# Filler matmuls on the tensor engine around the router of the second layer and the start of the expert phase

A Trainium2 kernel in raw Bass, reviewed for correctness before it was run.

## The reference

~~~python
import math
import jax
import jax.numpy as jnp
from jax import lax
import numpy as np
D_MODEL = 1024
BATCH = 1
SEQ = 256
DEPTH = 2
GRID_W = 64
CTX_LEN = 256
HEAD_DIM = 64
ATTN_SCALE = HEAD_DIM ** -0.5
BLOCK = 128
N_MIX_HEADS = D_MODEL // HEAD_DIM
A_HEADS = N_MIX_HEADS // 2
A_KV_HEADS = A_HEADS // 4
A_WINDOW = 128
B_HEADS = N_MIX_HEADS - A_HEADS
NA_KH_MAX = 8
NA_KW = 16
NA_QCOLS = 16
NA_KCOLS = 32
C_HEADS = D_MODEL // (2 * HEAD_DIM)
C_VDIM = 2 * HEAD_DIM
ROPE_THETA = 10000.0
ROPE_AXIS_DIM = HEAD_DIM // 2
FF_DIM = 256 * math.ceil(8 * D_MODEL / (3 * 256))
N_EXPERTS = 8
TOP_K = 2
EXPERT_FF = 7 * D_MODEL // 2
LN_EPS = 1e-5
N_EVEN = (DEPTH + 1) // 2
N_ODD = DEPTH // 2
DN_ALPHA = (2 * DEPTH) ** 0.25
DN_BETA = (8 * DEPTH) ** -0.25
MASK_VALUE = -1e30
A_Q = A_HEADS * HEAD_DIM
A_KV = A_KV_HEADS * HEAD_DIM
B_W = B_HEADS * HEAD_DIM
AB_SPLITS = [A_Q, A_Q + A_KV, A_Q + 2 * A_KV, A_Q + 2 * A_KV + B_W, A_Q + 2 * A_KV + 2 * B_W]
AB_IN = A_Q + 2 * A_KV + 3 * B_W
AB_OUT = A_Q + B_W
C_QK = C_HEADS * 2 * HEAD_DIM
C_OUT = C_HEADS * C_VDIM
C_IN = 2 * C_QK + C_OUT
kernel_name = 'hybrid_diffusion_trunk'
def _layernorm(x, g, b):
    xf = x.astype(jnp.float32)
    mu = jnp.mean(xf, axis=-1, keepdims=True)
    var = jnp.mean(jnp.square(xf - mu), axis=-1, keepdims=True)
    y = (xf - mu) * lax.rsqrt(var + LN_EPS) * g.astype(jnp.float32) + b.astype(jnp.float32)
    return y.astype(x.dtype)
def _rms_norm(x, g):
    xf = x.astype(jnp.float32)
    y = xf * lax.rsqrt(jnp.mean(jnp.square(xf), axis=-1, keepdims=True) + LN_EPS) * g.astype(jnp.float32)
    return y.astype(x.dtype)
def _rope_tables(n):
    t = jnp.arange(n, dtype=jnp.int32)
    row = (t // GRID_W).astype(jnp.float32)
    col = (t % GRID_W).astype(jnp.float32)
    inv = ROPE_THETA ** (-jnp.arange(0, ROPE_AXIS_DIM, 2, dtype=jnp.float32) / ROPE_AXIS_DIM)
    ar = row[:, None] * inv[None, :]
    ac = col[:, None] * inv[None, :]
    ang = jnp.concatenate([ar, ar, ac, ac], axis=-1)
    return jnp.cos(ang), jnp.sin(ang)
def _rope2d(x, cos, sin):
    x1, x2, x3, x4 = jnp.split(x, 4, axis=-1)
    rot = jnp.concatenate([-x2, x1, -x4, x3], axis=-1)
    shape = (1, cos.shape[0]) + (1,) * (x.ndim - 3) + (HEAD_DIM,)
    return (x * cos.reshape(shape) + rot * sin.reshape(shape)).astype(x.dtype)
def _window_gqa(q, k, v, kc, vc, sink):
    B, N, HA, Dh = q.shape
    KV = k.shape[2]
    G = HA // KV
    NB = N // BLOCK
    C = kc.shape[1]
    L = 3 * BLOCK
    qb = q.reshape(B, NB, BLOCK, KV, G, Dh)
    def band(t):
        tp = jnp.pad(t, ((0, 0), (BLOCK, BLOCK), (0, 0), (0, 0))).reshape(B, NB + 2, BLOCK, KV, Dh)
        return jnp.concatenate([tp[:, :-2], tp[:, 1:-1], tp[:, 2:]], axis=2)
    kb, vb = band(k), band(v)
    s_loc = jnp.einsum('bnqkgd,bnskd->bnkgqs', qb, kb, preferred_element_type=jnp.float32) * ATTN_SCALE
    qi = jnp.arange(BLOCK)[:, None]
    si = jnp.arange(L)[None, :]
    kpos = jnp.arange(NB)[:, None, None] * BLOCK - BLOCK + si[None]
    valid = (jnp.abs(si - BLOCK - qi) <= A_WINDOW)[None] & (kpos >= 0) & (kpos < N)
    s_loc = jnp.where(valid[None, :, None, None], s_loc, MASK_VALUE)
    s_ctx = jnp.einsum('bnqkgd,bckd->bnkgqc', qb, kc, preferred_element_type=jnp.float32) * ATTN_SCALE
    s_sink = jnp.broadcast_to(sink.reshape(KV, G, 1, 1).astype(jnp.float32), s_loc.shape[:-1] + (1,))
    p = jax.nn.softmax(jnp.concatenate([s_loc, s_ctx, s_sink], axis=-1), axis=-1).astype(v.dtype)
    o = (jnp.einsum('bnkgqs,bnskd->bnqkgd', p[..., :L], vb)
         + jnp.einsum('bnkgqc,bckd->bnqkgd', p[..., L:L + C], vc))
    return o.reshape(B, N, HA, Dh)
def _ctx_gqa(q, k, v, sink):
    B, C, HA, Dh = q.shape
    KV = k.shape[2]
    G = HA // KV
    qg = q.reshape(B, C, KV, G, Dh)
    s = jnp.einsum('bqkgd,bskd->bkgqs', qg, k, preferred_element_type=jnp.float32) * ATTN_SCALE
    s_sink = jnp.broadcast_to(sink.reshape(KV, G, 1, 1).astype(jnp.float32), s.shape[:-1] + (1,))
    p = jax.nn.softmax(jnp.concatenate([s, s_sink], axis=-1), axis=-1)[..., :C].astype(v.dtype)
    return jnp.einsum('bkgqs,bskd->bqkgd', p, v).reshape(B, C, HA, Dh)
def _ctx_mha(q, k, v):
    s = jnp.einsum('bqhd,bshd->bhqs', q, k, preferred_element_type=jnp.float32) * ATTN_SCALE
    p = jax.nn.softmax(s, axis=-1).astype(v.dtype)
    return jnp.einsum('bhqs,bshd->bqhd', p, v)
def _neighbourhood_attn(q, k, v, kc, vc, rpb, rows):
    B, N, H, Dh = q.shape
    KH = min(NA_KH_MAX, rows)
    NCB = GRID_W // NA_QCOLS
    S = KH * NA_KCOLS
    r = jnp.arange(rows)
    rs = jnp.clip(r - KH // 2, 0, rows - KH)
    key_rows = rs[:, None] + jnp.arange(KH)[None, :]
    qcols = jnp.arange(GRID_W).reshape(NCB, NA_QCOLS)
    kc0 = jnp.clip(jnp.arange(NCB) * NA_QCOLS - NA_KW // 2, 0, GRID_W - NA_KCOLS)
    key_cols = kc0[:, None] + jnp.arange(NA_KCOLS)[None, :]
    idx = (key_rows[:, None, :, None] * GRID_W + key_cols[None, :, None, :]).reshape(rows, NCB, S)
    kg = k[:, idx]
    vg = v[:, idx]
    qb = q.reshape(B, rows, NCB, NA_QCOLS, H, Dh)
    s = jnp.einsum('brjqhd,brjshd->brjhqs', qb, kg, preferred_element_type=jnp.float32) * ATTN_SCALE
    cs = jnp.clip(qcols - NA_KW // 2, 0, GRID_W - NA_KW)
    col_ok = (key_cols[:, None, :] >= cs[:, :, None]) & (key_cols[:, None, :] < cs[:, :, None] + NA_KW)
    mask = jnp.broadcast_to(col_ok[:, :, None, :], (NCB, NA_QCOLS, KH, NA_KCOLS)).reshape(NCB, NA_QCOLS, S)
    dr = key_rows - r[:, None]
    dc = key_cols[:, None, :] - qcols[:, :, None]
    dr_i = dr + NA_KH_MAX - 1
    dc_i = jnp.clip(dc + NA_KW - 1, 0, 2 * NA_KW - 2)
    bias = rpb[:, dr_i[:, None, None, :, None], dc_i[None, :, :, None, :]]
    bias = jnp.transpose(bias, (1, 2, 0, 3, 4, 5)).reshape(rows, NCB, H, NA_QCOLS, S).astype(jnp.float32)
    s = jnp.where(mask[None, None, :, None], s + bias[None], MASK_VALUE)
    s_ctx = jnp.einsum('brjqhd,bchd->brjhqc', qb, kc, preferred_element_type=jnp.float32) * ATTN_SCALE
    p = jax.nn.softmax(jnp.concatenate([s, s_ctx], axis=-1), axis=-1).astype(v.dtype)
    o = (jnp.einsum('brjhqs,brjshd->brjqhd', p[..., :S], vg)
         + jnp.einsum('brjhqc,bchd->brjqhd', p[..., S:], vc))
    return o.reshape(B, N, H, Dh)
def _mixer_ab(hx, hc, w_in, w_out, sink, rpb, cos, sin, with_ctx):
    B, N, _ = hx.shape
    rows = N // GRID_W
    def proj(h):
        T = h.shape[1]
        qa, ka, va, qb, kb, vb = jnp.split(h @ w_in, AB_SPLITS, axis=-1)
        return (qa.reshape(B, T, A_HEADS, HEAD_DIM), ka.reshape(B, T, A_KV_HEADS, HEAD_DIM),
                va.reshape(B, T, A_KV_HEADS, HEAD_DIM), qb.reshape(B, T, B_HEADS, HEAD_DIM),
                kb.reshape(B, T, B_HEADS, HEAD_DIM), vb.reshape(B, T, B_HEADS, HEAD_DIM))
    qa, ka, va, qb, kb, vb = proj(hx)
    qa_c, ka_c, va_c, qb_c, kb_c, vb_c = proj(hc)
    qa = _rope2d(qa, cos, sin)
    ka = _rope2d(ka, cos, sin)
    oa = _window_gqa(qa, ka, va, ka_c, va_c, sink)
    ob = _neighbourhood_attn(qb, kb, vb, kb_c, vb_c, rpb, rows)
    yx = jnp.concatenate([oa.reshape(B, N, A_Q), ob.reshape(B, N, B_W)], axis=-1) @ w_out
    if not with_ctx:
        return yx, None
    C = hc.shape[1]
    oa_c = _ctx_gqa(qa_c, ka_c, va_c, sink)
    ob_c = _ctx_mha(qb_c, kb_c, vb_c)
    yc = jnp.concatenate([oa_c.reshape(B, C, A_Q), ob_c.reshape(B, C, B_W)], axis=-1) @ w_out
    return yx, yc
def _diff_attn_block(q, k_all, v_all, lam):
    s = jnp.einsum('bqhid,bshid->bhiqs', q, k_all, preferred_element_type=jnp.float32) * ATTN_SCALE
    p = jax.nn.softmax(s, axis=-1)
    a = (p[:, :, 0] - lam * p[:, :, 1]).astype(v_all.dtype)
    return jnp.einsum('bhqs,bshe->bqhe', a, v_all)
def _mixer_c(hx, hc, w_in, w_out, lam_p, subln, lam_init, cos, sin, with_ctx):
    B, N, _ = hx.shape
    C = hc.shape[1]
    lp = lam_p.astype(jnp.float32)
    lam = jnp.exp(jnp.sum(lp[0] * lp[1])) - jnp.exp(jnp.sum(lp[2] * lp[3])) + lam_init
    def proj(h):
        T = h.shape[1]
        q, k, v = jnp.split(h @ w_in, [C_QK, 2 * C_QK], axis=-1)
        return (q.reshape(B, T, C_HEADS, 2, HEAD_DIM), k.reshape(B, T, C_HEADS, 2, HEAD_DIM),
                v.reshape(B, T, C_HEADS, C_VDIM))
    def finish(o, T):
        o = _rms_norm(o, subln) * (1.0 - lam_init)
        return o.reshape(B, T, C_OUT) @ w_out
    qx, kx, vx = proj(hx)
    qc, kc, vc = proj(hc)
    qx = _rope2d(qx, cos, sin)
    kx = _rope2d(kx, cos, sin)
    k_all = jnp.concatenate([kx, kc], axis=1)
    v_all = jnp.concatenate([vx, vc], axis=1)
    NB = N // BLOCK
    qblocks = jnp.moveaxis(qx.reshape(B, NB, BLOCK, C_HEADS, 2, HEAD_DIM), 1, 0)
    def one_block(qb):
        return _diff_attn_block(qb, k_all, v_all, lam)
    o = lax.map(one_block, qblocks)
    o = jnp.moveaxis(o, 0, 1).reshape(B, N, C_HEADS, C_VDIM)
    yx = finish(o, N)
    if not with_ctx:
        return yx, None
    yc = finish(_diff_attn_block(qc, kc, vc, lam), C)
    return yx, yc
def _swiglu(h, w_up, w_down):
    g, u = jnp.split(h @ w_up, 2, axis=-1)
    return (jax.nn.silu(g) * u) @ w_down
def _moe(h, w_router, w_up, w_down):
    B, T, D = h.shape
    hf = h.reshape(B * T, D)
    logits = (hf @ w_router).astype(jnp.float32)
    top_val, top_idx = lax.top_k(logits, TOP_K)
    top_w = jax.nn.softmax(top_val, axis=-1)
    gates = jnp.sum(jax.nn.one_hot(top_idx, N_EXPERTS, dtype=jnp.float32) * top_w[..., None], axis=1)
    gates = gates.astype(h.dtype)
    out = jnp.zeros_like(hf)
    for e in range(N_EXPERTS):
        out = out + gates[:, e:e + 1] * _swiglu(hf, w_up[e], w_down[e])
    return out.reshape(B, T, D)
def _lambda_init(layer):
    return 0.8 - 0.6 * math.exp(-0.3 * layer)
def setup_inputs(seed: int = 0) -> dict:
    key = jax.random.key(seed)
    ks = jax.random.split(key, 32)
    f32 = jnp.float32
    D = D_MODEL
    def nrm(i, shape, scale):
        return jax.random.normal(ks[i], shape, f32) * scale
    sd = D ** -0.5
    x = nrm(0, (BATCH, SEQ, D), 1.0)
    c = nrm(1, (BATCH, D), 1.0)
    ctx = nrm(2, (BATCH, CTX_LEN, D), 1.0)
    c_ctx = nrm(3, (D,), 1.0)
    w_mod = nrm(4, (DEPTH, D, 6 * D), 0.5 * sd)
    b_mod = nrm(5, (DEPTH, 6 * D), 0.02)
    ln_g = 1.0 + nrm(6, (DEPTH, 2, D), 0.02)
    ln_b = nrm(7, (DEPTH, 2, D), 0.02)
    w_in_ab = jnp.concatenate([
        nrm(8, (N_EVEN, D, A_Q + A_KV), sd),
        nrm(9, (N_EVEN, D, A_KV), sd * DN_BETA),
        nrm(10, (N_EVEN, D, 2 * B_W), sd),
        nrm(11, (N_EVEN, D, B_W), sd * DN_BETA),
    ], axis=-1)
    w_out_ab = nrm(12, (N_EVEN, AB_OUT, D), AB_OUT ** -0.5 * DN_BETA)
    sink_a = nrm(13, (N_EVEN, A_HEADS), 1.0)
    rpb_b = nrm(14, (N_EVEN, B_HEADS, 2 * NA_KH_MAX - 1, 2 * NA_KW - 1), 0.1)
    w_in_c = jnp.concatenate([
        nrm(15, (N_ODD, D, 2 * C_QK), sd),
        nrm(16, (N_ODD, D, C_OUT), sd * DN_BETA),
    ], axis=-1)
    w_out_c = nrm(17, (N_ODD, C_OUT, D), C_OUT ** -0.5 * DN_BETA)
    lam_c = nrm(18, (N_ODD, 4, HEAD_DIM), 0.1)
    subln_c = 1.0 + nrm(19, (N_ODD, C_VDIM), 0.02)
    w_ffn_up = nrm(20, (N_EVEN, D, 2 * FF_DIM), sd)
    w_ffn_down = nrm(21, (N_EVEN, FF_DIM, D), FF_DIM ** -0.5 * DN_BETA)
    w_router = nrm(22, (N_ODD, D, N_EXPERTS), sd)
    w_exp_up = nrm(23, (N_ODD, N_EXPERTS, D, 2 * EXPERT_FF), sd)
    w_exp_down = nrm(24, (N_ODD, N_EXPERTS, EXPERT_FF, D), EXPERT_FF ** -0.5 * DN_BETA)
    return {'x': x, 'c': c, 'ctx': ctx, 'c_ctx': c_ctx, 'w_mod': w_mod, 'b_mod': b_mod,
            'ln_g': ln_g, 'ln_b': ln_b, 'w_in_ab': w_in_ab, 'w_out_ab': w_out_ab, 'sink_a': sink_a,
            'rpb_b': rpb_b, 'w_in_c': w_in_c, 'w_out_c': w_out_c, 'lam_c': lam_c, 'subln_c': subln_c,
            'w_ffn_up': w_ffn_up, 'w_ffn_down': w_ffn_down, 'w_router': w_router,
            'w_exp_up': w_exp_up, 'w_exp_down': w_exp_down}
def reference(x, c, ctx, c_ctx, w_mod, b_mod, ln_g, ln_b, w_in_ab, w_out_ab, sink_a, rpb_b,
              w_in_c, w_out_c, lam_c, subln_c, w_ffn_up, w_ffn_down, w_router, w_exp_up, w_exp_down):
    B, N, D = x.shape
    C = ctx.shape[1]
    cos, sin = _rope_tables(N)
    sc = jax.nn.silu(c)
    scc = jax.nn.silu(c_ctx)
    for l in range(DEPTH):
        last = l == DEPTH - 1
        i = l // 2
        mod_x = (sc @ w_mod[l] + b_mod[l])[:, None, :]
        mod_c = (scc @ w_mod[l] + b_mod[l])[None, None, :]
        shx1, scx1, gx1, shx2, scx2, gx2 = jnp.split(mod_x, 6, axis=-1)
        shc1, scc1, gc1, shc2, scc2, gc2 = jnp.split(mod_c, 6, axis=-1)
        hx = x * (1.0 + scx1) + shx1
        hc = ctx * (1.0 + scc1) + shc1
        if l % 2 == 0:
            yx, yc = _mixer_ab(hx, hc, w_in_ab[i], w_out_ab[i], sink_a[i], rpb_b[i], cos, sin, not last)
        else:
            yx, yc = _mixer_c(hx, hc, w_in_c[i], w_out_c[i], lam_c[i], subln_c[i], _lambda_init(l),
                              cos, sin, not last)
        x = _layernorm(DN_ALPHA * x + gx1 * yx, ln_g[l, 0], ln_b[l, 0])
        if l % 2 == 0:
            ffn = functools_free_ffn = (lambda h, _i=i: _swiglu(h, w_ffn_up[_i], w_ffn_down[_i]))
        else:
            ffn = (lambda h, _i=i: _moe(h, w_router[_i], w_exp_up[_i], w_exp_down[_i]))
        if not last:
            ctx = _layernorm(DN_ALPHA * ctx + gc1 * yc, ln_g[l, 0], ln_b[l, 0])
            h = jnp.concatenate([ctx * (1.0 + scc2) + shc2, x * (1.0 + scx2) + shx2], axis=1)
            f = ffn(h)
            ctx = _layernorm(DN_ALPHA * ctx + gc2 * f[:, :C], ln_g[l, 1], ln_b[l, 1])
            x = _layernorm(DN_ALPHA * x + gx2 * f[:, C:], ln_g[l, 1], ln_b[l, 1])
        else:
            f = ffn(x * (1.0 + scx2) + shx2)
            x = _layernorm(DN_ALPHA * x + gx2 * f, ln_g[l, 1], ln_b[l, 1])
    return x
_drawn_inputs = setup_inputs
def setup_inputs(seed=0):
    import zlib
    import numpy as np
    out = dict(_drawn_inputs(seed))
    spreads = {}
    factors = {'b_mod': 4.75,
     'w_in_ab': 2.885,
     'w_out_ab': 3.748,
     'sink_a': 64.0,
     'rpb_b': 8.0,
     'lam_c': 3.185,
     'subln_c': 45.409}
    for name, (base, spread) in spreads.items():
        noise = np.random.default_rng([zlib.crc32(name.encode()), seed]).standard_normal(out[name].shape)
        drawn = base * np.exp(spread * noise) if base else spread * noise
        out[name] = jnp.asarray(drawn.astype(out[name].dtype))
    for name, factor in factors.items():
        out[name] = (out[name] * factor).astype(out[name].dtype)
    return out
~~~

## The kernel before

This version passed the check below.

Parts that the change does not touch are left out, as marked.

~~~python
import math
from contextlib import ExitStack
import numpy as np
import concourse.bass as bass
from concourse import mybir
F32 = mybir.dt.float32
F32R = mybir.dt.float32r
U32 = mybir.dt.uint32
I32 = mybir.dt.int32
ALU = mybir.AluOpType
ACT = mybir.ActivationFunctionType
AX = mybir.AxisListType
P = 128
D = 1024
KT = D // P
SEQ = 256
CTX = 256
BLK = 4
TOK = BLK * P
DEPTH = 2
HD = 64
GRID_W = 64
ROWS = SEQ // GRID_W
A_HEADS = 8
A_KV = 2
B_HEADS = 8
C_HEADS = 8
KH_MAX = 8
NKW = 16
WINDOW = 128
FF = 2816
FT = FF // P
DU = 1 + (FT - 2) // 4
NE = 8
EFF = 3584
EFT = EFF // P
EPS = 1e-5
ALPHA = (2 * DEPTH) ** 0.25
SCALE = HD ** -0.5
MASK = -1e30 / SCALE
LAM_INIT = 0.8 - 0.6 * math.exp(-0.3)
CW = 2048
MOD_UNITS = 12
MQ = 4
MOD_PRE, MOD_ATT, MOD_DOWN = 2, 7, 2
MOD_LAST = MOD_PRE + MOD_ATT + MOD_DOWN
LANE = 32
RING = 4
MRING = 8
DR = 2 * ROWS - 1
DC = 2 * NKW - 1
ZL = 2 * GRID_W - 1
C_ID, C_ROT, C_MA, C_MB, C_COS, C_SIN, C_IOTA = 0, 128, 256, 768, 832, 1088, 1344
C_ALL = 1352
NS = 3
BIG = 2 * P
SLOTS = BIG + NS * LANE
PARTS = SEQ // LANE
NC = NE * PARTS
NI = 9
TC, TE = 8, 48
M_TRI, M_IOTA, M_I32, M_ONE, M_SUM = 0, 128, 384, 512, 640
M_THR, M_KEY, M_C, M_E, M_T0, M_KROW, M_3N, M_NI, M_SLOT = 672, 673, 674, 675, 676, 677, 685, 693, 702
M_FIRST = M_SLOT + NS * NI
M_NJ = M_FIRST + 1
CM_ALL = M_NJ + NE
def shape_constants():
# ... lines 68 to 77 left out
    for b in range(2):
        qi = b * P + np.arange(P)[:, None]
        ki = np.arange(SEQ)[None, :]
        cn[:, C_MA + b * SEQ:C_MA + (b + 1) * SEQ] = np.where(np.abs(qi - ki) <= WINDOW, 0.0, MASK)
    col = (np.arange(P) % GRID_W)[:, None]
    start = np.clip(col - NKW // 2, 0, GRID_W - NKW)
# ... lines 84 to 96 left out
def item_constants():
# ... lines 98 to 102 left out
    cm[:, M_SUM:M_SUM + LANE] = np.tile(np.eye(LANE, dtype=np.float32), (P // LANE, 1))
# ... lines 104 to 121 left out
def trunk(nc, x, ctx_in, vecs, consts, item_consts, w_mod, ln_g, ln_b, w_in_ab, w_out_ab, sink_a, rpb, w_in_c,
          w_out_c, lam_c, subln, w_up, w_down, w_router, w_eup, w_edown, out):
    ctx = ExitStack()
    with ctx:
# ... lines 126 to 128 left out
        def sem(name):
            return ctx.enter_context(nc.semaphore(name))
        K = 1024
        X = sb("X", [P, BLK, D], F32, 0)
        HH = sb("HH", [P, KT, TOK], F32R, 16 * K)
        HL = sb("HL", [P, KT, TOK], F32R, 32 * K)
        ROWS_AT = sb("ROWS_AT", [P, KT, TOK], F32, 32 * K)
        RAW = sb("RAW", [P, RING, CW], F32, 48 * K)
        WH = sb("WH", [P, 2, CW], F32R, 80 * K)
        WL = sb("WL", [P, 2, CW], F32R, 96 * K)
        CN = sb("CN", [P, C_ALL], F32, 112 * K)
        o = 112 * K + 5440
        assert 4 * C_ALL <= 5440
        ZERO = sb("ZERO", [P, 512], F32, o); o += 2048
        VT = sb("VT", [P, 160], F32, o); o += 640
        ST = sb("ST", [P, KT, LANE], F32, o); o += 1024
        MODC = sb("MODC", [P, DEPTH, 48, 2], F32, o); o += 768
        SINK = sb("SINK", [P, A_HEADS], F32, o); o += 32
        LAMP = sb("LAMP", [P, 4 * HD], F32, o); o += 1024
        SUBC = sb("SUBC", [P, 1], F32, o); o += 32
        SM = sb("SM", [P, 384], F32, o); o += 1536
        IDX = sb("IDX", [P, 2, 8], U32, o); o += 64
        R0 = 125 * K
        assert o <= R0, o
        F = sb("F", [P, KT, TOK], F32, R0)
        ROWS_PRE = sb("ROWS_PRE", [P, 2, 512], F32, R0 + 58 * K)
        RAWF = sb("RAWF", [P, 2, CW], F32, R0 + 16 * K)
        QT = sb("QT", [P, 8, TOK], F32, R0)
        KTT = sb("KTT", [P, 8, TOK], F32, R0 + 16 * K)
        V0 = sb("V0", [P, BLK, 640], F32, R0 + 32 * K)
        BIAS = sb("BIAS", [P, 2, B_HEADS, SEQ], F32, R0 + 42 * K)
        V1 = sb("V1", [P, BLK, D], F32, R0 + 32 * K)
        TQ = sb("TQ", [P, P], F32, R0 + 48 * K)
        S = sb("S", [P, 2, 4, 512], F32, R0 + 58 * K)
        SX = sb("SX", [P, 4, 512], F32, 80 * K)
        PT = sb("PT", [P, 2, 512], F32, R0 + 74 * K)
        PT0 = sb("PT0", [P, 4, 512], F32, R0 + 74 * K)
        OSB = sb("OSB", [P, D], F32, R0 + 78 * K)
        OSBX = sb("OSBX", [P, D], F32, R0 + 52 * K)
        VR = sb("VR", [112, P], F32, R0 + 62 * K)
        VRN = sb("VRN", [48, P], F32, R0 + 62 * K + 512)
        ZP = sb("ZP", [B_HEADS * DR, ZL + 1], F32, R0 + 64 * K)
        GT = sb("GT", [P, FT, TOK], F32, R0)
        GH = sb("GH", [P, 2, 4, TOK], F32R, R0 + 44 * K)
        GL = sb("GL", [P, 2, 4, TOK], F32R, 16 * K)
        T = sb("T", [P, 2, 512], F32, R0 + 60 * K)
        GATE = sb("GATE", [P, 2, D], F32, R0 + 64 * K)
        LNR = sb("LNR", [P, 2, D], F32, R0 + 72 * K)
        TMP = sb("TMP", [P, 512], F32, R0 + 80 * K)
        WR = sb("WR", [P, KT, LANE], F32, 113 * K)
        LSUM = sb("LSUM", [P, SEQ], F32, R0 + 48 * K)
        NST = EFT // 4
        up_order = [(0, 0), (0, 1), ("big", 0), (0, 2), (0, 3), (1, 0), ("big", 1), (1, 1),
                    (1, 2), (1, 3), ("big", 2), (2, 0), (2, 1), (2, 2), ("big", 3), (2, 3)]
        UPI = NS * NST
        WITH2 = 4
        GATHERS = {3: (0, 1), 4: (2, 3), 5: (4,), 6: (5,)}
        TRAILING = {4: (6,), 5: (7,), 6: ()}
        STATIC = 6
# ... lines 188 to 201 left out
        CPI = len(order)
        BPI = 6 * NST
        SPI = CPI - BPI
# ... lines 205 to 209 left out
        FS = sb("FS", [P, KT, NS * LANE], F32, 0)
        SEL = sb("SEL", [P, 2, 640], F32, 3 * K)
        GA = sb("GA", [P, EFT, BIG], F32, 16 * K)
        HE = sb("HE", [P, KT, BIG], F32R, 44 * K)
        LE = sb("LE", [P, KT, BIG], F32R, 52 * K)
        FE = sb("FE", [P, KT, BIG], F32, 16 * K)
        TH = sb("TH", [P, 2, 4, BIG], F32R, 44 * K)
        BH = sb("BH", [P, 2, CW], F32R, 60 * K)
        RAWA = sb("RAWA", [P, 4, CW], F32, 76 * K)
        RAWAL = sb("RAWAL", [P, 4, CW], F32R, 76 * K)
        GATE3 = sb("GATE3", [P, D], F32, R0 + 32 * K)
        TMP3 = sb("TMP3", [P, 512], F32, R0 + 36 * K)
        BACK = sb("BACK", [P, 5, 2 * P], F32, 112 * K + 512)
        BACKR = sb("BACKR", [P, 5, 2 * P], F32R, 112 * K + 512)
        YLO = sb("YLO", [P, 4, 512], F32R, 0)
        YG = sb("YG", [P, 4, 512], F32, 0)
        YLB = sb("YLB", [P, 5, 512], F32R, 32 * K)
        RAWB = sb("RAWB", [P, MRING - 4, CW], F32, R0)
        RAWBL = sb("RAWBL", [P, MRING - 4, CW], F32R, R0)
        LNR3 = sb("LNR3", [P, 2, D], F32, 92 * K)
        GS = sb("GS", [P, NS, EFT, LANE], F32, R0 + 40 * K)
        o = R0 + 40 * K + 4 * NS * EFT * LANE
        MT = sb("MT", [P, 2, 512], F32, o); o += 4096
        AF = sb("AF", [P, 2, 512], F32, o); o += 4096
        TL = sb("TL", [P, 2, 4, BIG], F32R, 52 * K)
        SSIL = sb("SSIL", [P, NS, P], F32, o); o += 4 * NS * P
        assert o <= R0 + 60 * K
        CM = sb("CM", [P, CM_ALL], F32, R0 + 60 * K)
        o = R0 + 60 * K + 4 * CM_ALL + (-4 * CM_ALL) % 32
        SR = sb("SR", [P, 368], F32, o); o += 4 * 368
        TAB = sb("TAB", [1, 96], I32, o); o += 4 * 96
        SST = sb("SST", [P, 3, 256], F32, o)
        YLX = sb("YLX", [P, 512], F32R, o); o += 3072
        YA = sb("YA", [P, 2, 512], F32, o)
        YAH = sb("YAH", [P, 2, 512], F32R, o); o += 4096
        YS = sb("YS", [P, NS, 512], F32, o)
        YSH = sb("YSH", [P, NS, 512], F32R, o); o += 6144
        assert o <= R0 + 82624, o - R0
        o = 112 * K + 512 + 5 * 2 * P * 4
        ACC = [sb(f"ACC{i}", [P, 512], F32, at) for i, at in enumerate((108 * K, 110 * K, R0 + 82624, o))]
        MX = lambda g: SM[:, (g % 2) * 8:(g % 2) * 8 + 8]
        MM = lambda g: SM[:, 16 + (g % 2) * 4:20 + (g % 2) * 4]
        NM = lambda g: SM[:, 24 + (g % 2) * 4:28 + (g % 2) * 4]
        SU = lambda g: SM[:, 32 + (g % 2) * 4:36 + (g % 2) * 4]
        SD = lambda g: SM[:, 40 + (g % 2) * 4:44 + (g % 2) * 4]
        SE = lambda g: SM[:, 48 + (g % 2) * 4:52 + (g % 2) * 4]
        RI = lambda g: SM[:, 56 + (g % 2) * 4:60 + (g % 2) * 4]
        LT = SM[:, 64:72]
        LAM = SM[:, 72:73]
        SS = lambda q: SM[:, 256 + 16 * q:264 + 16 * q]
        SR2 = lambda q: SM[:, 264 + 16 * q:272 + 16 * q]
        ST6 = SM[:, 96:144].rearrange("p (b s) -> p b s", b=4)
        MV = SM[:, 144:152].rearrange("p (b s) -> p b s", b=4)
        SV = SM[:, 152:156]
        SQ = SM[:, 156:160]
        RS = SM[:, 160:164]
        NMR = SM[:, 164:168]
        M8 = SM[:, 176:192].rearrange("p (b e) -> p b e", b=2)
        IF = SM[:, 192:208].rearrange("p (b e) -> p b e", b=2)
        DIF, EXD, SUD = SM[:, 208:210], SM[:, 210:212], SM[:, 212:214]
        WTOP = SM[:, 214:218].rearrange("p (b r) -> p b r", b=2)
        OH = SM[:, 288:320].rearrange("p (b r e) -> p b r e", b=2, r=2)
        OHW = SM[:, 320:352].rearrange("p (b r e) -> p b r e", b=2, r=2)
        MASKS = SR[:, 0:16].rearrange("p (b e) -> p b e", b=2)
        MASKP = SR[:, 16:144].rearrange("p (b c) -> p b c", b=2)
        POS = SR[:, 144:288].rearrange("p (b c) -> p b c", b=2)
        KEYC, RANK, PRES0, PRES, NIT, IDXC, RANKX, PRESX = (SR[0:NC, 288 + i:289 + i] for i in range(8))
        KEYR, CMPR = SR[0:NC, 296:304], SR[0:NC, 304:312]
        CHOICE = SR[0:NC, 320:320 + (NS + 1) * NI]
        MODF = SM[:, 352:368].rearrange("p (g k) -> p g k", g=2)
        GW = SM[:, 224:240].rearrange("p (b e) -> p b e", b=2)
        SLOTW = lambda n: SM[:, 368 + n:369 + n]
        PS = ctx.enter_context(nc.psum_tensor("PS", [P, 8, 512], F32))
        fbias = nc.dram_tensor("bias_rows", [B_HEADS * DR, GRID_W, ZL], F32, kind="Internal").ap()
        ident = CN[:, C_ID:C_ID + P]
        def mod_row(u):
            if u < MOD_PRE:
# ... lines 287 to 314 left out
        C_UP = len(chunks)
# ... lines 316 to 318 left out
        C_DN = len(chunks)
# ... lines 320 to 334 left out
        C_MOE = len(chunks)
# ... lines 336 to 444 left out
        s_ge = sem("router_exp_done")
        s_rm = sem("routing_mask_ready")
        s_rk = sem("ranks_and_counts_in_psum")
        s_pr = sem("expert_ranks_ready")
# ... lines 449 to 498 left out
        NPT = 4 * NG0 + 2 * len(groups[1])
# ... lines 500 to 549 left out
        PB = 6
# ... lines 551 to 639 left out
        def _(sp):
            sp.dma_start(VR[:, :], vecs[0:112, :]).then_inc(s_const, 16)
            sp.dma_start(VRN[:, :], vecs[112:160, :]).then_inc(s_const, 16)
            sp.dma_start(CN[:, :], consts).then_inc(s_const, 16)
            def load_tokens(half):
                cols = slice(half * 512, (half + 1) * 512)
# ... lines 646 to 756 left out
        def _(pe):
            mm = nc.tensor.matmul
            def mm3(ps, ah, al, bh, bl, start, stop):
                mm(ps, ah, bh, start=start, stop=False)
                mm(ps, ah, bl, start=False, stop=False)
                return mm(ps, al, bh, start=False, stop=stop)
            pe.wait_ge(s_const, 48)
            nc.tensor.transpose(PS[:, 7, 0:112], VR[:, :], CN[0:112, C_ID:C_ID + 112])
            nc.tensor.transpose(PS[:, 7, 112:160], VRN[:, :], CN[0:48, C_ID:C_ID + 48]).then_inc(s_vt, 1)
            def mod_columns(u):
                pe.wait_ge(s_modrow, u + 1)
                bank, at = column_place(u)
                for h in range(2):
                    last = nc.tensor.transpose(PS[:, bank, at + h * P:at + (h + 1) * P], mod_row(u)[:, h, :], ident)
                last.then_inc(s_modcol, 1)
            def mod_chunk(m):
# ... lines 773 to 778 left out
                for k in range(2):
                    for j in range(4):
                        last = mm(PS[j * LANE:(j + 1) * LANE, bank, at:at + 256], ST[:, 2 * q + k, :], w[:, k, j, :],
                                  start=(q == 0 and k == 0), stop=(q == MQ - 1 and k == 1))
                last.then_inc(s_modused, 1)
            def turn_tokens(dts):
                for dt in dts:
# ... lines 786 to 788 left out
                    for b in range(4):
                        last = nc.tensor.transpose(PS[:, token_bank(dt), b * P:(b + 1) * P],
                                                   X[:, b, dt * P:(dt + 1) * P], ident)
                    last.then_inc(s_hps, 1)
            def first_half(t, w, j, ks):
                for k in ks:
                    if t == 0:
                        pe.wait_ge(s_hr, k + 1)
                    cols = slice(j * P, (j + 1) * P)
                    mm3(PS[:, tile_bank(0, t), :], kview("s", WH[:, w, :])[:, k, cols], kview("s", WL[:, w, :])[:, k, cols],
                        HH[:, k, :], HL[:, k, :], k == 0, False)
            pe.wait_ge(s_silu, 2)
            pe.wait_ge(s_stz, 1)
            turn_tokens(range(0, 4))
            for m in range(MQ):
                mod_chunk(m)
            mod_columns(0)
            pe.wait_ge(s_lo, 1)
            first_half(0, 0, 0, range(0, 2))
            mod_chunk(MQ)
            first_half(0, 0, 0, range(2, 4))
            mod_chunk(MQ + 1)
            pe.wait_ge(s_modc, 1)
            turn_tokens(range(4, 6))
            first_half(1, 0, 1, range(0, 4))
            turn_tokens(range(6, KT))
            mod_chunk(MQ + 2)
            mod_chunk(MQ + 3)
            pe.wait_ge(s_lo, 2)
            first_half(2, 1, 0, range(0, 4))
            pe.wait_ge(s_xt, KT)
            mod_columns(1)
            first_half(3, 1, 1, range(0, 4))
            def h_phase(h):
                bs = ln_blocks(h) if h == 3 else (0, 1, 2, 3)
                pe.wait_ge(s_ln, ln_before[h])
                for dt in range(KT):
                    if dt >= 4:
                        pe.wait_ge(s_hf, h_before[h] + dt - 3)
                    for b in bs:
                        last = nc.tensor.transpose(PS[:, dt % 4, b * P:(b + 1) * P],
                                                   X[:, b, dt * P:(dt + 1) * P], ident)
                    last.then_inc(s_hps, 1)
            def h_router():
                for b in (2, 3):
                    pe.wait_ge(s_xh, ln_before[2] + b - 1)
                    for dt in range(KT):
                        last = nc.tensor.transpose(PS[:, dt // 4 * 2 + b - 2, dt % 4 * P:(dt % 4 + 1) * P],
                                                   X[:, b, dt * P:(dt + 1) * P], ident)
                        if dt % 4 == 3:
                            last.then_inc(s_hps, 1)
            def h_halves():
                for n, b in enumerate(ln_blocks(0)):
                    turn, j = divmod(n, 2)
                    if n == 3:
                        first_up(0)
                    pe.wait_ge(s_xh, n + 1)
                    if j == 0:
                        pe.wait_ge(s_yread, 4 + 4 * turn)
                    for dt in range(KT):
                        bank, at = half_place(1, turn, dt)
                        last = nc.tensor.transpose(PS[:, bank, at + j * P:at + (j + 1) * P],
                                                   X[:, b, dt * P:(dt + 1) * P], ident)
                        if j == 1:
                            last.then_inc(s_hps, 1)
            def turn_latents(n):
                if n == 0:
                    pe.wait_ge(s_yread, y_read[1] + 4)
                    pe.wait_ge(s_modrow, MOD_UNITS)
                    pe.wait_ge(s_modc, MOD_UNITS)
                pe.wait_ge(s_xh, ln_before[1] + n + 1)
                for dt in range(KT):
                    bank, at = half_place(2, 0, dt)
                    last = nc.tensor.transpose(PS[:, bank, at + n * P:at + (n + 1) * P],
                                               X[:, ln_blocks(1)[n], dt * P:(dt + 1) * P], ident)
                    if n == 1:
                        last.then_inc(s_hps, 1)
            def turn_context(part):
                pe.wait_ge(s_xh, ln_before[1] + BLK)
                if part == 0:
                    pe.wait_ge(s_yread, y_read[1] + 8)
                else:
                    pe.wait_ge(s_hf, h_before[2] + KT + 4)
                for dt in range(4 * part, 4 * part + 4):
                    bank, at = half_place(2, 1, dt)
                    for j in range(2):
                        last = nc.tensor.transpose(PS[:, bank, at + j * P:at + (j + 1) * P],
                                                   X[:, ln_blocks(1)[2 + j], dt * P:(dt + 1) * P], ident)
                    last.then_inc(s_hps, 1)
            def early_pair(ps, h, w, q, toks):
# ... lines 879 to 892 left out
            def gates(p):
                l, seg = p // 2, 2 if p % 2 == 0 else 5
                for s, st in ((0, 1), (1, 0)) if l == 0 else ((1, 0),):
                    for half in range(2):
                        for j in range(4):
                            col = MODC[:, l, seg * 8 + half * 4 + j, st:st + 1].to_broadcast([P, P])
                            last = nc.tensor.transpose(PS[:, gate_bank(p, s, half), j * P:(j + 1) * P], col, ident)
                        last.then_inc(s_gps, 1)
            def split_ready(c):
                pe.wait_ge(s_lo, c + 1)
                return c % 2
            def rope(l, i, tiles):
                for n, tt, j in rope_tiles(l, i):
                    pe.wait_ge(s_qdr, tiles)
                    if n >= 2:
                        pe.wait_ge(s_rope, n - 1)
                    mm(PS[:, 6 + n % 2, 0:SEQ], CN[:, C_ROT:C_ROT + P], tt[:, j, CTX:TOK],
                       start=True, stop=True).then_inc(s_rps, 1)
            def project(l):
                t0 = 0 if l == 0 else NT0
# ... lines 913 to 982 left out
            def attention0():
# ... lines 984 to 986 left out
                def scores(gi, b, g, units):
                    nk = n_keys(0, b)
                    for j in units:
# ... lines 990 to 993 left out
                        hp = slice(half * HD, half * HD + HD)
                        mm(PS[:, u % 2, 0:nk], QT[hp, qt, b * P:(b + 1) * P], KTT[hp, kt, 0:nk],
                           start=True, stop=True).then_inc(s_sc, 1)
                def turn(i, b, g, j):
                    nk = n_keys(0, b)
# ... lines 999 to 1002 left out
                    for kt in range(nk // P):
                        last = nc.tensor.transpose(PS[:, 2 + n % 2, kt * P:(kt + 1) * P],
                                                   probs0(i)[:, j, kt * P:(kt + 1) * P], ident)
                    last.then_inc(s_ptp, 1)
                def weigh(i, b, g, pair):
# ... lines 1008 to 1011 left out
                    for kt in range(nk // P):
                        for h in range(2):
                            j = 2 * pair + h
                            last = mm(PS[h * HD:(h + 1) * HD, 4 + i % 2, pair * P:(pair + 1) * P],
                                      values(0, g, j)[:, kt, :], PT0[:, j, kt * P:(kt + 1) * P],
                                      start=(kt == 0), stop=(kt == nk // P - 1))
# ... lines 1018 to 1038 left out
            def attention1():
                pe.wait_ge(s_qdr, NT0 + NT1)
                pe.wait_ge(s_rope, N_ROPE)
                def scores(i):
                    gi, (b, g) = NG0 + i, groups[1][i]
                    for j in range(4):
# ... lines 1045 to 1047 left out
                        hp = slice(half * HD, half * HD + HD)
                        mm(PS[:, S1_BANKS[j], :], QT[hp, qt, b * P:(b + 1) * P], KTT[hp, kt, :],
                           start=True, stop=True).then_inc(s_sc, 1)
                def turn(i):
                    gi = NG0 + i
                    for j in range(2):
# ... lines 1054 to 1056 left out
                        for kt in range(4):
                            last = nc.tensor.transpose(PS[:, 2 + n % 2, kt * P:(kt + 1) * P],
                                                       S[:, gi % 2, 2 * j, kt * P:(kt + 1) * P], ident)
                        last.then_inc(s_ptp, 1)
                def weigh(i):
# ... lines 1062 to 1065 left out
                    for j in range(2):
                        n = pts_before(gi) + j
                        pe.wait_ge(s_ptc, n + 1)
                        for kt in range(4):
                            last = mm(PS[:, 4 + i % 2, j * P:(j + 1) * P], PT[:, n % 2, kt * P:(kt + 1) * P],
                                      values(1, g, j)[:, kt, :], start=(kt == 0), stop=(kt == 3))
                    last.then_inc(s_ops, 1)
                def turn_block(q):
                    pe.wait_ge(s_ob, q + 1)
                    pe.wait_ge(s_exp, 4 * (NG0 + NG1))
                    for half in range(2):
                        for j in range(4):
                            last = nc.tensor.transpose(PS[:, turn1_bank(q, half), j * P:(j + 1) * P],
                                                       osb1(q)[:, (half * 4 + j) * P:(half * 4 + j + 1) * P], ident)
                        last.then_inc(s_otp, 1)
                scores(0)
# ... lines 1082 to 1159 left out
                            mod_columns(MOD_PRE + MOD_ATT + i // 2 - 1)
                        if (nh, u) == (1, DU - 1) and n >= 2:
                            turn_latents(n - 2)
                    if u < DU - 1:
                        last.then_inc(s_dn, 1)
                    if i == 0:
                        pe.wait_ge(s_mul, FT)
                        gates(1)
                    if 1 <= i <= 2 * MOD_DOWN:
                        pe.wait_ge(s_gate, 8)
                        for n in range(2):
                            mod_chunk(MQ * (MOD_PRE + MOD_ATT) + 2 * (i - 1) + n)
                    if i in (DU + 2, DU + 3):
                        pe.wait_ge(s_yread, y_read[1] + 3)
                        for n in range(2):
                            mod_chunk(MQ * MOD_LAST + 2 * (i - DU - 2) + n)
                    if i == DU + 4:
                        mod_columns(MOD_LAST)
                    c += 1
            def router():
                pe.wait_ge(s_wr, 16)
                for k in (0, 4, 1, 5, 2, 6, 3, 7):
                    if k < 4:
                        pe.wait_ge(s_hf, h_before[3] + k + 1)
                    else:
                        pe.wait_ge(s_hfv, k - 3)
                    lane = k % 4 * LANE
                    last = mm(PS[lane:lane + LANE, 4, 0:SEQ], WR[:, k, :], F[:, k, CTX:TOK],
                              start=(k < 4), stop=(k >= 4))
                last.then_inc(s_lp, 1)
                pe.wait_ge(s_cm, 16)
                pe.wait_ge(s_ll, 1)
                for b in range(2):
                    last = mm(PS[:, 5, b * NE:(b + 1) * NE], LSUM[:, b * P:(b + 1) * P], CM[:, M_SUM:M_SUM + NE],
                              start=True, stop=True)
                last.then_inc(s_lg, 1)
                gates(3)
                tri, one = CM[:, M_TRI:M_TRI + P], CM[:, M_ONE:M_ONE + P]
                pe.wait_ge(s_rm, 1)
                for b in range(2):
                    mm(PS[0:NC, 3, 8:16], one[:, 0:NC], MASKS[:, b, :], start=(b == 0), stop=(b == 1))
                pe.wait_ge(s_rm, 2)
                for b in range(2):
                    last = mm(PS[0:NC, 3, 0:1], MASKP[:, b, :], one[:, 0:1], start=(b == 0), stop=(b == 1))
                last.then_inc(s_rk, 1)
                mm(PS[:, 2, 0:8], tri, MASKS[:, 0, :], start=True, stop=True)
                mm(PS[:, 2, 8:16], tri, MASKS[:, 1, :], start=True, stop=False)
                mm(PS[:, 2, 8:16], one, MASKS[:, 0, :], start=False, stop=True).then_inc(s_rk, 1)
                pe.wait_ge(s_pr, 1)
                mm(PS[0:NC, 3, 16:24], one[0:NC, 0:NC], CMPR, start=True, stop=True).then_inc(s_nd, 1)
                pe.wait_ge(s_bsel, 1)
                mm(PS[0:1, 4, 0:NI], CM[0:NC, M_E:M_E + 1], CHOICE[:, NS * NI:], start=True, stop=True).then_inc(s_bte, 1)
                pe.wait_ge(s_pp, 1)
                mm(PS[0:NC, 3, 24:25], tri[0:NC, 0:NC], PRESX, start=True, stop=True).then_inc(s_ix, 1)
                pe.wait_ge(s_isel, 1)
                n = (NS + 1) * NI
                mm(PS[0:1, 3, 32:32 + n], CM[0:NC, M_C:M_C + 1], CHOICE, start=True, stop=True)
                mm(PS[0:1, 3, 72:72 + NS * NI], CM[0:NC, M_E:M_E + 1], CHOICE[:, 0:NS * NI], start=True,
                   stop=True).then_inc(s_tb, 1)
            def gather_small(dt):
                for b in range(2):
                    last = mm(PS[:, 7 if dt < 4 else 6, dt % 4 * NS * LANE:(dt % 4 + 1) * NS * LANE],
                              X[:, 2 + b, dt * P:(dt + 1) * P], SEL[:, b, BIG:SLOTS], start=(b == 0), stop=(b == 1))
                if dt % 4 == 3:
                    last.then_inc(s_gsm, 1)
            def gather_big(dt):
                for b in range(2):
                    last = mm(PS[:, dt // 2, dt % 2 * BIG:(dt % 2 + 1) * BIG], X[:, 2 + b, dt * P:(dt + 1) * P],
                              SEL[:, b, 0:BIG], start=(b == 0), stop=(b == 1))
                if dt % 2 == 1:
                    last.then_inc(s_gat, 2)
            def gather(i, dt):
                if dt >= 2:
                    pe.wait_ge(s_gev, i * KT + (dt - 1))
                for b in range(2):
                    last = mm(PS[:, 7 if dt % 2 == 0 else 1, 0:SLOTS], X[:, 2 + b, dt * P:(dt + 1) * P],
                              SEL[:, b, 0:SLOTS], start=(b == 0), stop=(b == 1))
                last.then_inc(s_gat, 1)
            def scatter_split(bank, b, n, start, last_half=False):
                hi = YAH[:, n, :] if n < 2 else YSH[:, n - 2, :]
                lo = YLB[:, n, :] if last_half else YLO[:, n, :] if n < 4 else YLX[:, :]
                at = BACKR[:, n, b * P:(b + 1) * P]
                mm(PS[:, bank, :], at, hi, start=start, stop=False)
                return mm(PS[:, bank, :], at, lo, start=False, stop=(n == 1 + NS))
            def scatter_half(b, bank, last_half):
                for n in range(2 + NS):
                    last = scatter_split(bank, b, n, n == 0, last_half)
                last.then_inc(s_sc2, 1)
            def scatter_last(sources):
                for bank, b in ((7, 0), (1, 1)):
                    for n in sources:
                        if n == 1 + NS:
                            mm(PS[:, bank, :], BACKR[:, n, b * P:(b + 1) * P].bitcast(F32), YS[:, n - 2, :], start=False,
                               stop=True)\
                                .then_inc(s_sc2, 1)
                        else:
                            scatter_split(bank, b, n, n == 2)
            def experts():
                pe.wait_ge(s_tab, 1)
                pe.wait_ge(s_sel, 1)
                pe.wait_ge(s_ln, ln_before[3])
                pe.wait_ge(s_gate, 12)
                for dt in range(KT):
                    gather_small(dt)
                def phases(i):
                    first = isinstance(i, int)
                    def big_up(st, kq):
                        a = 4 * st + kq
                        if st == 0 and kq % 2 == 0:
                            pe.wait_ge(s_he, i * 2 + (kq // 2 + 1))
                        if a == 0 and not first:
                            pe.wait_ge(s_gev, i * KT + KT)
                        pe.wait_ge(s_blo, i * BPI + (BPI + a + 1))
                        wh = BH[:, a % 2, :].rearrange("p (k g n) -> p k g n", k=2, g=2)
                        wl = expert_low(big_place(a, i)).rearrange("p (k g n) -> p k g n", k=2, g=2)
                        for g in range(2):
                            if kq == 0 and st >= 1:
                                pe.wait_ge(s_bmul if g else s_bsil, i * (2 * NST) + 2 * st)
                            if kq == 0 and st == 0 and g:
                                if first:
                                    pe.wait_ge(s_gev, KT)
                                    pe.wait_ge(s_fev, KT // 2)
                                else:
                                    pe.wait_ge(s_ylo, i * 10 - 1)
                            for k in range(2):
                                kt = kq * 2 + k
                                for s in range(2):
                                    sl = slice(s * P, (s + 1) * P)
                                    last = mm3(PS[:, 2 * g + s, :], HE[:, kt, sl], LE[:, kt, sl],
                                               wh[:, k, g, :], wl[:, k, g, :], kt == 0, kt == KT - 1)
                        last.then_inc(s_bused, 1)
                    def small_up(st, j, kq):
                        n = unit_at(st, j, i)
                        q = (order1 if first else order).index((j, "u", st, kq))
                        if kq == 0:
                            if n >= 2:
# ... lines 1296 to 1305 left out
                        for k in range(2):
                            kt = 2 * kq + k
                            for a in range(4):
                                last = mm(PS[a * LANE:(a + 1) * LANE, sum_bank(n), 0:256],
                                          FS[:, kt, j * LANE:(j + 1) * LANE], w[:, k, a, :],
                                          start=(kt == 0), stop=(kt == KT - 1))
                        last.then_inc(s_sused, 1)
                    def small_turn(n):
# ... lines 1314 to 1316 left out
                        for h in range(2):
                            last = nc.tensor.transpose(PS[:, 7, h * P:(h + 1) * P],
                                                       SST[:, n % 3, h * P:(h + 1) * P], ident)
                        last.then_inc(s_stp, 1)
                    def big_turn(st, s):
# ... lines 1322 to 1331 left out
                        for k in range(4):
                            last = nc.tensor.transpose(PS[:, big_turn_bank(st, s), k * P:(k + 1) * P], AF[:, s, k * P:(k + 1) * P], ident)
                        last.then_inc(s_btp, 1)
                    def back_turn(part):
# ... lines 1336 to 1340 left out
                        for m in range(4 * part, min(4 * part + 4, 10)):
                            last = nc.tensor.transpose(PS[:, 6, m % 4 * P:(m % 4 + 1) * P],
                                                       SEL[:, m % 2, m // 2 * P:(m // 2 + 1) * P], ident)
                        last.then_inc(s_gtp, 1)
                    def big_down(nh, st):
# ... lines 1346 to 1358 left out
                    def small_down(nh, st, j, more):
# ... lines 1360 to 1370 left out
                        for k in range(4):
                            last = mm(PS[k * LANE:(k + 1) * LANE, 4 + j, :], GS[:, j, st * 4 + k, :], w[:, k, :],
                                      start=(st == 0), stop=(st == NST - 1))
                        last.then_inc(s_sused, 1)
# ... lines 1375 to 1419 left out
                    def up():
                        if first:
                            up_head()
                        for st in range(2 if first else 0, NST):
# ... lines 1424 to 1430 left out
                            if st == 0 and not first:
                                pe.wait_ge(s_ylo, i * 10)
                                scatter_half(0, 6, True)
                            if st >= 1:
                                big_turn(st - 1, 0)
# ... lines 1436 to 1442 left out
                            if st == 0 and not first:
                                pe.wait_ge(s_myd, i * 4 - 1)
                                scatter_half(1, 6, True)
                            if st == 1:
                                back_turn(0)
# ... lines 1448 to 1509 left out
                with pe.Fori(0, last_i) as i:
                    phases(i)[1](True)
                    phases(i + 1)[0]()
                phases(last_i)[1](False)
# ... lines 1514 to 1525 left out
        def _(act):
# ... lines 1527 to 1693 left out
            def root_table():
                fn(SM[:, 247:248], CN[:, C_IOTA:C_IOTA + 1], ACT.Sqrt)
            def block(p, n):
                b = ln_blocks(p)[n]
# ... lines 1698 to 1965 left out
            with act.Fori(0, last_i) as i:
                phases(i)[1](True)
                phases(i + 1)[0]()
            phases(last_i)[1](False)
# ... lines 1970 to 1973 left out
        def _(dve):
# ... lines 1975 to 2039 left out
            def mask_biases():
                dve.wait_ge(s_bl, 16 * ROWS * ROWS)
                for b in range(2):
                    rows = BIAS[:, b, :, :].rearrange("p h (r c) -> p (h r) c", r=ROWS)
                    mask = CN[:, C_MB:C_MB + GRID_W].unsqueeze(1).to_broadcast([P, B_HEADS * ROWS, GRID_W])
                    link(v.scalar_tensor_tensor(rows, rows, 1.0 / SCALE, mask, ALU.mult, ALU.add))
            def fold(l, seg, j):
# ... lines 2047 to 2066 left out
            def rope(l, i):
                cos, sin = CN[:, C_COS:C_COS + SEQ], CN[:, C_SIN:C_SIN + SEQ]
                turned = OSB if l == 0 else OSBX
                for n, tt, j in rope_tiles(l, i):
# ... lines 2071 to 2082 left out
            def attention0():
# ... lines 2084 to 2086 left out
                def front(gi, b, g):
                    nk = n_keys(0, b)
                    two = b >= 2
                    for j in range(4):
# ... lines 2091 to 2095 left out
                        if two:
                            add = CN[:, C_MA + (b - 2) * SEQ:C_MA + (b - 1) * SEQ] if g < 2 else \
                                BIAS[:, b - 2, 4 * (g - 2) + j, :]
                            v.tensor_tensor_reduce(out=probs0(gi)[:, j, CTX:TOK], in0=PS[:, u % 2, CTX:TOK], in1=add,
# ... lines 2100 to 2382 left out
            link(v.max_index(IDX[:, 1, :], M8[:, 1, :], logits[:, 1, :]))
            iota = CN[:, C_IOTA:C_IOTA + NE].unsqueeze(1).unsqueeze(1).to_broadcast([P, 2, 2, NE])
            link(v.tensor_tensor(OH, iota, IDX[:, :, 0:2].unsqueeze(3).to_broadcast([P, 2, 2, NE]), ALU.is_equal))
            v.tensor_tensor(MASKS, OH[:, :, 0, :], OH[:, :, 1, :], ALU.add).then_inc(s_rm, 1)
            dve.wait_ge(s_rm, 1)
            parts = lambda m: m.rearrange("p b (e t) -> p b e t", t=PARTS)
            v.tensor_copy(parts(MASKP), MASKS.unsqueeze(3).to_broadcast([P, 2, NE, PARTS])).then_inc(s_rm, 1)
            v.tensor_tensor(DIF, M8[:, :, 1], M8[:, :, 0], ALU.subtract).then_inc(s_gx, 1)
            dve.wait_ge(s_rk, 1)
# ... lines 2392 to 2642 left out
            with dve.Fori(0, last_i) as i:
                phases(i)[1](True)
                phases(i + 1)[0]()
            chain_sem[0], chain[0], term[0] = s_dve2, 0, 0
            phases(last_i)[1](False)
INPUTS = ["x", "ctx", "vecs", "consts", "item_consts", "w_mod", "ln_g", "ln_b", "w_in_ab", "w_out_ab", "sink_a", "rpb_b",
# ... lines 2649 to 2657 left out
def kernel(**inputs):
# ... lines 2659 to 2673 left out
    for name in INPUTS:
        a = given[name]
        arrays["in_" + name] = a
        args.append(nc.dram_tensor("in_" + name, a.shape, mybir.dt.from_np(a.dtype), kind="ExternalInput").ap())
    args.append(nc.dram_tensor("out_0", (1, SEQ, D), F32, kind="ExternalOutput").ap())
# ... lines 2679 to 2681 left out
~~~

## The change

The change keeps the PE array busy while it waits for layer norm, routing and table results, so that its clock does not fall back before the router and expert matmuls. A helper `spin(n)` issues fp32 matmuls of the identity with 512 constant columns into PSUM bank 5, and nothing consumes the result. It is called before each layer-norm wait in `h_router`, once in `router` after the routing mask is ready, and once, as `spin(2)`, at the start of `experts`.

~~~diff
--- before.py
+++ after.py
@@ -828,10 +828,14 @@
                     for b in bs:
                         last = nc.tensor.transpose(PS[:, dt % 4, b * P:(b + 1) * P],
                                                    X[:, b, dt * P:(dt + 1) * P], ident)
                     last.then_inc(s_hps, 1)
+            def spin(n):
+                for _ in range(n):
+                    mm(PS[:, 5, :], ident, CN[:, C_MA:C_MA + 512], start=True, stop=True)
             def h_router():
                 for b in (2, 3):
+                    spin(4 - b)
                     pe.wait_ge(s_xh, ln_before[2] + b - 1)
                     for dt in range(KT):
                         last = nc.tensor.transpose(PS[:, dt // 4 * 2 + b - 2, dt % 4 * P:(dt % 4 + 1) * P],
                                                    X[:, b, dt * P:(dt + 1) * P], ident)
@@ -1193,8 +1197,10 @@
                     last = mm(PS[:, 5, b * NE:(b + 1) * NE], LSUM[:, b * P:(b + 1) * P], CM[:, M_SUM:M_SUM + NE],
                               start=True, stop=True)
                 last.then_inc(s_lg, 1)
                 gates(3)
+                pe.wait_ge(s_rm, 1)
+                spin(1)
                 tri, one = CM[:, M_TRI:M_TRI + P], CM[:, M_ONE:M_ONE + P]
                 pe.wait_ge(s_rm, 1)
                 for b in range(2):
                     mm(PS[0:NC, 3, 8:16], one[:, 0:NC], MASKS[:, b, :], start=(b == 0), stop=(b == 1))
@@ -1254,8 +1260,9 @@
                                 .then_inc(s_sc2, 1)
                         else:
                             scatter_split(bank, b, n, n == 2)
             def experts():
+                spin(2)
                 pe.wait_ge(s_tab, 1)
                 pe.wait_ge(s_sel, 1)
                 pe.wait_ge(s_ln, ln_before[3])
                 pe.wait_ge(s_gate, 12)
~~~

## The check

The check is the build for the chip, then a run in the instruction-level simulator with its race detector on. The run must end, and the outputs must be finite and agree with the reference within bounds. The ways it can end:

A. it passes
B. a data race: two accesses to the same memory (SBUF, PSUM or DRAM) that nothing orders, a PSUM bank conflict among them
C. a semaphore race: a wait that different increments can meet, or an increment or clear that is not ordered with a wait and can change what the wait sees
D. deadlock or hang: instructions wait on each other for ever, whether the build finds the cycle, the simulator stops, or the run times out
E. NaN or inf turns up in an output or on the way
F. wrong values: finite, but they differ from the reference by more than the check allows
G. a read of memory that was never written or still holds another tile's data, or an access out of bounds
H. the build refuses the kernel: no space, an operand or instruction that the hardware rules do not allow, or a check of the builder such as low-precision accumulation
I. the chip stops the program with an error

## The review, before the run

`spin` adds no increment, so every semaphore count is unchanged. The extra `pe.wait_ge(s_rm, 1)` repeats the wait that already follows it, and DVE reaches that increment without needing PE to pass this point. What needs checking is the bank that `spin` writes and the bytes that it reads.

**Bank 5 in `router`.** DVE reads the logits from bank 5 after `s_lg`. The increment `.then_inc(s_rm, 1)` on `MASKS` follows `v.max_index(IDX[:, 1, :], M8[:, 1, :], logits[:, 1, :])` through linked instructions. `spin(1)` waits for it, so the logits have been consumed.

**Bank 5 in `experts`.** `spin(2)` runs before `s_gate, 12`, so a gate held in bank 5 would be at risk. However, `gates(3)` is issued right after the logits without waiting for their reader, so its banks cannot include 5. The later `small_down` into `4 + j` opens with `start=(st == 0)` on the same engine. Safe.

**Bank 5 in `h_router`.** The transposes use banks 0 to 3. The attention outputs in 4 and 5 were consumed before `s_ob`, on which `turn_block` waits. The banks of the second layer's output projection are not shown. If bank 5 held one of them, `spin(2)` ahead of the `s_xh` wait would overwrite it. This is a lesser suspicion.

**Source bytes.** `ident` is CN columns 0 to 127, at 112K to 112K+512. `BACK` starts at 112K+512, so `ident` survives. The moving operand `CN[:, C_MA:C_MA + 512]` is columns 256 to 767, at byte 1024 to 3072 of CN, that is 113K to 115K. Three other tensors lie there: `BACK`, `BACKR` on the same bytes as `BACK`, and `WR`.

- `BACK` covers 112K+512 to 112K+5632. It is filled only after `back_turn`, which follows every `spin` in PE order and signals `s_gtp`. Safe.
- `WR = sb("WR", [P, KT, LANE], F32, 113 * K)` takes 8 × 32 × 4 = 1024 bytes, so 113K to 114K. That is exactly columns 256 to 511 of CN, the first half of what `spin` streams.

The layout reuses the window mask once layer 0's attention has finished with it. A DMA then writes the router weights there and signals `s_wr`. PE's visible wait for it is `pe.wait_ge(s_wr, 16)` at the top of `router`, after `h_router`.

All three matmuls from `spin(4 - b)` in `h_router` (two for b=2, one for b=3) therefore read 113K to 114K before PE has observed that DMA. The neighbouring `s_xh` waits concern layer-norm output, not these bytes. The DMA page of the Trainium skill says that only the full completion count shows that data has landed.

The opposite order would need the load to be held until PE has passed these spins. The load's gate is not shown, but the weights are wanted immediately after `h_router`, and nothing needed such a gate before. A race detector should report the PE read against the DMA write even if the load usually finishes long before.

The spins in `router` and `experts` follow the `s_wr` wait and are ordered.

**Numerics and legality.** The bytes were written as masks, so while they still hold them there is no unwritten read. Masks of −8e30 times 0 or 1 stay finite. An fp32 output of 512 columns fills exactly one bank. The result is discarded, and the next group in bank 5 starts with `start=True`, so output values do not change.

The least trusted place is `spin(4 - b)` in `h_router`, because of its CN operand that shares bytes with `WR`.

A 17%, B 74%, C 1%, D 1%, E 1%, F 3%, G 2%, H 1%, I 0%.

Forecast: B

## The result

The version failed with a data race.

~~~text
RaceCondition: Single-core race (core 0)
READ(CN_56) without proper synchronization with prior op WRITE(WR_91) which is Pool instruction #43, but this READ is only synchronized with Pool instructions through #7.
Prior Instruction I-3118 :  PL Memset out=[dt.float32@WR_91_set:[[256, 128], [1, 256]]] mode=Const constant=0  update:S[router_pad_zeroed]++1
Current Instruction I-7977 :  PE Matmult out=[dt.float32@PS_set+2560:[[4096, 128], [1, 512]]] in=[dt.float32@CN_56_set+256:[[1352, 128], [1, 512]], dt.float32@CN_56_set:[[1352, 128], [1, 128]]] start_tensor_calc=True stop_tensor_calc=True tile_size=(128, 128) tile_position=(0, 0) 
~~~

## The repair

A later version passed the same check. Against the failing version:

~~~diff
--- before.py
+++ after.py
@@ -825,19 +825,19 @@
                 for dt in range(KT):
                     if dt >= 4:
                         pe.wait_ge(s_hf, h_before[h] + dt - 3)
                     for b in bs:
                         last = nc.tensor.transpose(PS[:, dt % 4, b * P:(b + 1) * P],
                                                    X[:, b, dt * P:(dt + 1) * P], ident)
                     last.then_inc(s_hps, 1)
             def spin(n):
                 for _ in range(n):
-                    mm(PS[:, 5, :], ident, CN[:, C_MA:C_MA + 512], start=True, stop=True)
+                    mm(PS[:, 5, :], ident, CN[:, C_COS:C_COS + 512], start=True, stop=True)
             def h_router():
                 for b in (2, 3):
                     spin(4 - b)
                     pe.wait_ge(s_xh, ln_before[2] + b - 1)
                     for dt in range(KT):
                         last = nc.tensor.transpose(PS[:, dt // 4 * 2 + b - 2, dt % 4 * P:(dt % 4 + 1) * P],
                                                    X[:, b, dt * P:(dt + 1) * P], ident)
                         if dt % 4 == 3:
                             last.then_inc(s_hps, 1)
~~~

## Why

`spin` streams `CN[:, C_MA:C_MA + 512]` through the PE array. `C_MA` is 256, so the operand is columns 256 to 767 of CN. CN starts at 112K, so these columns lie at 113K to 115K.

`WR = sb("WR", [P, KT, LANE], F32, 113 * K)` is placed by hand on the same memory. It takes 8 × 32 = 256 fp32 columns, 113K to 114K, which is CN columns 256 to 511. The first half of the operand of `spin` is therefore WR.

The tool message agrees number by number:
- The read is `CN_56_set+256` with `[1, 512]`: offset 256 is `C_MA`.
- The output is `PS_set+2560`: 5 × 512, so bank 5, as in `PS[:, 5, :]`.
- The earlier write is a Pool memset of zero over `[1, 256]` of `WR_91_set`, the whole of WR.

That memset is Pool instruction #43. When PE issues the matmul it has synchronised with Pool only through #7, so nothing orders the read after the write.

Before the change, the visible PE read of these bytes as WR was in `router`, behind `pe.wait_ge(s_wr, 16)`, and that version passed. `h_router` has no such wait. Its three `spin(4 - b)` matmuls (two for b = 2, one for b = 3) come before that wait if `h_router` is called before `router`; the call lines are left out. The spins in `router` and `experts` come after matmuls that already read WR without complaint, so they cannot well be the first report. The message does not name the call. I-7977 is thus most likely from `h_router`, but no line printed counts it out.

The repair changes one expression, to `CN[:, C_COS:C_COS + 512]`. `C_COS` is 832, so the columns are 832 to 1343, which are exactly the cosine and sine tables. They lie at 112K + 3328 to 112K + 5376, past the end of WR at 112K + 2048. CN is loaded before PE starts: `pe.wait_ge(s_const, 48)` covers it. The bytes shared with WR are gone, so this race is removed and not merely hidden.

The new columns still lie under `BACK`, which spans 112K + 512 to 112K + 5632. `back_turn`, which transposes SEL on PE and signals `s_gtp`, comes after every spin in PE order. The lines that fill BACK are left out, but the passing run found no conflict there.

The spin counts, their positions, the added `pe.wait_ge(s_rm, 1)` and the use of bank 5 are the same in the failing and the passing version. None of them was by itself the fault. The passing run also answers, for this check, whether bank 5 held live data at those points.

Moving the wait for `s_wr` ahead of the spins in `h_router` might also order the accesses, but the filler would then wait for the weights and read the data of `WR`, another tensor, through `CN`. Not run.

The evidence does not settle whether the DMA that loads WR also raced with these reads. Only one pair is reported.

## On a chip

Probably no wrong output on a chip: the racing read feeds only bank 5, the bytes are masks, zeros or router weights, and the visible later groups in that bank open with `start`, so the product is discarded. The Trainium skill's architecture overview calls unsynchronised concurrent access to the same memory a real hazard, but here it would reach only a value that nothing uses. This rests on the code shown; no run on a chip is shown.

## The review in hindsight

The review chose the right letter and the right bytes. The deciding step was turning `C_MA` into an address and comparing it with every other tensor placed near 112K: "That is exactly columns 256 to 511 of CN, the first half of what `spin` streams." It then compared the position of `spin(4 - b)` with the wait on `s_wr`, and found the spins in `router` and `experts` ordered.

One detail was off. It predicted a report of "the PE read against the DMA write", while the tool named a Pool memset of all 256 columns of WR. The printed sizes hinted at a second writer: WR has `LANE` = 32 columns per k-tile, but the router has only `NE` = 8 experts, so the other 24 columns are probably filled by something other than the weights. This does not alter the cause or the letter.

The lesser suspicion about bank 5 in `h_router` was not borne out, since the repaired version keeps that bank and passes.

## What to carry to other kernels

A filler instruction whose result nobody reads still has operands, and the race detector holds them to the same ordering as any other. When tensors are placed at fixed addresses, turn each new operand into a byte range and compare it with every tensor that overlaps it, including those that take over the bytes later in the kernel. Look for all writers of the overlapping tensor, the zeroing of padding included, and choose a source whose bytes are still untouched at that point, as the repair did. Check too that the next writer of those bytes is ordered after the filler's read, and that the bank the filler writes holds nothing that is still to be read.
